# Reordering the splitting of the third and fourth projection weights, and their matmuls, in the opening normalisation phase

A Trainium2 kernel in Tile, reviewed for correctness before it was run.

## The reference

~~~python
import jax, jax.numpy as jnp
from jax import lax
import numpy as np
D_MODEL = 1024
BATCH = 1
SEQ = 512
DEPTH = 1
CHUNK = 64
QUERY_BLOCK = 128
HEAD_DIM = 64
SB_HEADS = 8
RW_HEADS = 8
BRANCH_WIDTH = 512
N_BRANCHES = 2
DECAY_LORA = 64
ICLR_LORA = 64
GATE_LORA = 160
D_FF = 2816
CONV_WIDTH = 3
NORM_EPS = 1e-6
GN_EPS = 64e-5
SB_COLS = 3 * BRANCH_WIDTH
RW_COLS = 3 * BRANCH_WIDTH + DECAY_LORA + ICLR_LORA + GATE_LORA
GATE_COLS = N_BRANCHES * D_MODEL
IN_COLS = SB_COLS + RW_COLS + GATE_COLS
kernel_name = "stickbreak_rwkv7_gated_hybrid"
def rmsnorm(x, g):
    x32 = x.astype(jnp.float32)
    y = x32 * lax.rsqrt(jnp.mean(x32 * x32, axis=-1, keepdims=True) + NORM_EPS) * g
    return y.astype(x.dtype)
def stick_breaking_attention(q, k, v):
    seq, dh = q.shape[2], q.shape[3]
    scale = dh ** -0.5
    outs = []
    for blk in range(seq // QUERY_BLOCK):
        q0 = blk * QUERY_BLOCK
        q1 = q0 + QUERY_BLOCK
        qb = q[:, :, q0:q1]
        kb = k[:, :, :q1]
        vb = v[:, :, :q1]
        z = jnp.einsum('bhqd,bhkd->bhqk', qb, kb) * scale
        t_pos = q0 + jnp.arange(QUERY_BLOCK)
        s_pos = jnp.arange(q1)
        strict = s_pos[None, :] < t_pos[:, None]
        log_keep = jnp.where(strict, jax.nn.log_sigmoid(-z), 0.0)
        after = lax.cumsum(log_keep, axis=3, reverse=True) - log_keep
        weights = jnp.where(strict, jnp.exp(jax.nn.log_sigmoid(z) + after), 0.0)
        outs.append(jnp.einsum('bhqk,bhkd->bhqd', weights, vb))
    return jnp.concatenate(outs, axis=2)
def token_shift(p, mu):
    prev = jnp.pad(p, ((0, 0), (1, 0), (0, 0)))[:, :-1]
    return p + (prev - p) * mu
def rwkv7_recurrence(r, w, k, v, a, b):
    bsz, _, h, n = r.shape
    def step(state, inp):
        r_t, w_t, k_t, v_t, a_t, b_t = inp
        sa = jnp.einsum('bhvk,bhk->bhv', state, a_t)
        state = (state * w_t[:, :, None, :] + sa[..., None] * b_t[:, :, None, :]
                 + v_t[..., None] * k_t[:, :, None, :])
        y = jnp.einsum('bhvk,bhk->bhv', state, r_t)
        return state, y
    xs = tuple(jnp.moveaxis(t, 1, 0) for t in (r, w, k, v, a, b))
    s0 = jnp.zeros((bsz, h, n, n), jnp.float32)
    _, ys = lax.scan(step, s0, xs)
    return jnp.moveaxis(ys, 0, 1)
def causal_depthwise_conv(u, w, bias):
    c = u.shape[-1]
    y = lax.conv_general_dilated(
        u, w[:, None, :].astype(u.dtype), window_strides=(1,),
        padding=[(CONV_WIDTH - 1, 0)], dimension_numbers=('NWC', 'WIO', 'NWC'),
        feature_group_count=c)
    return y + bias
def hybrid_layer(x, attn_norm_g, w_in, q_norm_g, k_norm_g, rwkv_shift_mu, decay_base, decay_up,
                 iclr_base, iclr_up, out_gate_up, key_k, key_a, bonus_rk, group_norm_w,
                 group_norm_b, branch_gate_b, w_branch, w_out, ffn_norm_g, w_ffn_up,
                 ffn_conv_w, ffn_conv_b, w_ffn_down):
    bsz, seq, _ = x.shape
    f32 = jnp.float32
    heads = lambda t: t.reshape(bsz, seq, -1, HEAD_DIM)
    h = rmsnorm(x, attn_norm_g)
    proj = h @ w_in
    p_sb, p_rw, p_gate = jnp.split(proj, [SB_COLS, SB_COLS + RW_COLS], axis=-1)
    q_sb, k_sb, v_sb = jnp.split(p_sb, 3, axis=-1)
    q_sb = rmsnorm(heads(q_sb), q_norm_g).astype(f32).transpose(0, 2, 1, 3)
    k_sb = rmsnorm(heads(k_sb), k_norm_g).astype(f32).transpose(0, 2, 1, 3)
    v_sb = heads(v_sb).astype(f32).transpose(0, 2, 1, 3)
    o_sb = stick_breaking_attention(q_sb, k_sb, v_sb)
    o_sb = o_sb.transpose(0, 2, 1, 3).reshape(bsz, seq, BRANCH_WIDTH).astype(x.dtype)
    xs = token_shift(p_rw, rwkv_shift_mu).astype(f32)
    c1 = BRANCH_WIDTH
    offs = [c1, 2 * c1, 3 * c1, 3 * c1 + DECAY_LORA, 3 * c1 + DECAY_LORA + ICLR_LORA]
    r, k, v, w_lo, a_lo, g_lo = jnp.split(xs, offs, axis=-1)
    w_log = -jax.nn.softplus(-(decay_base + jnp.tanh(w_lo) @ decay_up)) - 0.5
    decay = jnp.exp(-jnp.exp(w_log))
    iclr = jax.nn.sigmoid(iclr_base + a_lo @ iclr_up)
    gate = jax.nn.sigmoid(g_lo) @ out_gate_up
    kk = heads(k * key_k)
    kk = kk / jnp.maximum(jnp.linalg.norm(kk, axis=-1, keepdims=True), 1e-12)
    k = k * (1.0 + (iclr - 1.0) * key_a)
    rh, wh, kh, vh, ah = heads(r), heads(decay), heads(k), heads(v), heads(iclr)
    y = rwkv7_recurrence(rh, wh, kh, vh, -kk, kk * ah)
    mu = jnp.mean(y, axis=-1, keepdims=True)
    var = jnp.mean(jnp.square(y - mu), axis=-1, keepdims=True)
    y = ((y - mu) * lax.rsqrt(var + GN_EPS)).reshape(bsz, seq, BRANCH_WIDTH)
    y = y * group_norm_w + group_norm_b
    bonus = jnp.sum(rh * kh * bonus_rk, axis=-1, keepdims=True) * vh
    o_rw = ((y + bonus.reshape(bsz, seq, BRANCH_WIDTH)) * gate).astype(x.dtype)
    branches = jnp.stack([o_sb, o_rw], axis=2)
    up = jnp.einsum('bsnc,ncd->bsnd', branches, w_branch)
    gates = jax.nn.sigmoid(p_gate.reshape(bsz, seq, N_BRANCHES, D_MODEL) + branch_gate_b)
    mixed = jnp.sum(gates * up, axis=2)
    x = x + mixed @ w_out
    h2 = rmsnorm(x, ffn_norm_g)
    u = causal_depthwise_conv(h2 @ w_ffn_up, ffn_conv_w, ffn_conv_b)
    u_gate, u_val = jnp.split(u, 2, axis=-1)
    x = x + (jax.nn.silu(u_gate) * u_val) @ w_ffn_down
    return x
def setup_inputs(seed: int = 0) -> dict:
    key = jax.random.key(seed)
    ks = jax.random.split(key, 26)
    L = DEPTH
    def nrm(k, shape, scale):
        return scale * jax.random.normal(k, shape, jnp.float32)
    def gain(k, shape):
        return 1.0 + 0.02 * jax.random.normal(k, shape, jnp.float32)
    return {
        "x": jax.random.normal(ks[0], (BATCH, SEQ, D_MODEL), jnp.float32),
        "attn_norm_g": gain(ks[1], (L, D_MODEL)),
        "w_in": nrm(ks[2], (L, D_MODEL, IN_COLS), D_MODEL ** -0.5),
        "q_norm_g": gain(ks[3], (L, HEAD_DIM)),
        "k_norm_g": gain(ks[4], (L, HEAD_DIM)),
        "rwkv_shift_mu": jax.random.uniform(ks[5], (L, RW_COLS), jnp.float32),
        "decay_base": jax.random.uniform(ks[6], (L, BRANCH_WIDTH), jnp.float32, minval=-6.0, maxval=1.0),
        "decay_up": nrm(ks[7], (L, DECAY_LORA, BRANCH_WIDTH), 0.5 * DECAY_LORA ** -0.5),
        "iclr_base": jax.random.uniform(ks[8], (L, BRANCH_WIDTH), jnp.float32, minval=-1.0, maxval=1.0),
        "iclr_up": nrm(ks[9], (L, ICLR_LORA, BRANCH_WIDTH), 0.5 * ICLR_LORA ** -0.5),
        "out_gate_up": nrm(ks[10], (L, GATE_LORA, BRANCH_WIDTH), GATE_LORA ** -0.5),
        "key_k": 0.85 + 0.02 * jax.random.normal(ks[11], (L, BRANCH_WIDTH), jnp.float32),
        "key_a": gain(ks[12], (L, BRANCH_WIDTH)),
        "bonus_rk": nrm(ks[13], (L, RW_HEADS, HEAD_DIM), 0.1),
        "group_norm_w": gain(ks[14], (L, BRANCH_WIDTH)),
        "group_norm_b": nrm(ks[15], (L, BRANCH_WIDTH), 0.02),
        "branch_gate_b": nrm(ks[16], (L, N_BRANCHES, D_MODEL), 0.02),
        "w_branch": nrm(ks[17], (L, N_BRANCHES, BRANCH_WIDTH, D_MODEL), BRANCH_WIDTH ** -0.5),
        "w_out": nrm(ks[18], (L, D_MODEL, D_MODEL), D_MODEL ** -0.5),
        "ffn_norm_g": gain(ks[19], (L, D_MODEL)),
        "w_ffn_up": nrm(ks[20], (L, D_MODEL, 2 * D_FF), D_MODEL ** -0.5),
        "ffn_conv_w": nrm(ks[21], (L, CONV_WIDTH, 2 * D_FF), CONV_WIDTH ** -0.5),
        "ffn_conv_b": nrm(ks[22], (L, 2 * D_FF), 0.02),
        "w_ffn_down": nrm(ks[23], (L, D_FF, D_MODEL), D_FF ** -0.5),
    }
def reference(x, attn_norm_g, w_in, q_norm_g, k_norm_g, rwkv_shift_mu, decay_base, decay_up,
              iclr_base, iclr_up, out_gate_up, key_k, key_a, bonus_rk, group_norm_w,
              group_norm_b, branch_gate_b, w_branch, w_out, ffn_norm_g, w_ffn_up,
              ffn_conv_w, ffn_conv_b, w_ffn_down):
    for layer in range(DEPTH):
        x = hybrid_layer(
            x, attn_norm_g[layer], w_in[layer], q_norm_g[layer], k_norm_g[layer],
            rwkv_shift_mu[layer], decay_base[layer], decay_up[layer], iclr_base[layer],
            iclr_up[layer], out_gate_up[layer], key_k[layer], key_a[layer], bonus_rk[layer],
            group_norm_w[layer], group_norm_b[layer], branch_gate_b[layer], w_branch[layer],
            w_out[layer], ffn_norm_g[layer], w_ffn_up[layer], ffn_conv_w[layer],
            ffn_conv_b[layer], w_ffn_down[layer])
    return x
_drawn_inputs = setup_inputs
def setup_inputs(seed=0):
    import zlib
    import numpy as np
    out = dict(_drawn_inputs(seed))
    spreads = {}
    factors = {'attn_norm_g': 3.549,
     'q_norm_g': 200.0,
     'k_norm_g': 200.0,
     'decay_up': 7.688,
     'key_k': 200.0,
     'key_a': 8.0,
     'group_norm_w': 185.15,
     'group_norm_b': 191.933,
     'branch_gate_b': 8.0,
     'ffn_norm_g': 21.847,
     'ffn_conv_b': 22.493}
    for name, (base, spread) in spreads.items():
        noise = np.random.default_rng([zlib.crc32(name.encode()), seed]).standard_normal(out[name].shape)
        drawn = base * np.exp(spread * noise) if base else spread * noise
        out[name] = __import__('jax').numpy.asarray(drawn.astype(out[name].dtype))
    for name, factor in factors.items():
        out[name] = (out[name] * factor).astype(out[name].dtype)
    return out
~~~

## The kernel before

This version passed the check below.

Parts that the change does not touch are left out, as marked.

~~~python
import math
from contextlib import ExitStack
import concourse.bass as bass
import concourse.tile as tile
from concourse import mybir
from concourse._compat import with_exitstack
F32 = mybir.dt.float32
F32R = mybir.dt.float32r
BF16 = mybir.dt.bfloat16
AF = mybir.ActivationFunctionType
ALU = mybir.AluOpType
PSUM = bass.MemoryType.PSUM
DRAM = bass.MemoryType.DRAM
P = 128
D = 1024
T = 512
KT = D // P
BW = 512
DFF = 2816
NFF = DFF // P
SBC = 3 * BW
RWC = 3 * BW + 64 + 64 + 160
GOFF = SBC + RWC
CH = 64
NC = T // CH
GAM = math.exp(-0.5)
NORM_EPS = 1e-6
GN_EPS = 64e-5
NEG = -1.0e30
_SPEC = [("ag", 8), ("fg", 8), ("mu", 15), ("db", 4), ("ib", 4), ("keyk", 4), ("keya", 4), ("rk", 4),
         ("gw", 4), ("gb", 4), ("bg", 16), ("qg", 1), ("kg", 1),
         ("cw0", 44), ("cw1", 44), ("cw2", 44), ("cb", 44)]
VOFF = {}
# ... lines 34 to 37 left out
NVEC = _o
NVEC1 = VOFF["cw0"]
_ORDER = mybir.DependencyInfo(mybir.DependencyClass.NoSync, mybir.DependencyReason.DATA)
SET_LE = "natural_log_exp_and_others"
SET_SG = "sigmoid_and_others"
SET_SI = "silu_and_others"
@with_exitstack
def hybrid_block(ctx: ExitStack, tc: tile.TileContext, xT, w_in, vecs, decay_up, iclr_up, out_gate_up,
                 w_branch, w_out, w_up, w_down, out):
    nc = tc.nc
    V, A, G, PE = nc.vector, nc.scalar, nc.gpsimd, nc.tensor
    state = {"load": None, "members": [], "funcs": ()}
    def load_set(name, funcs):
        ld = A.preload_act_table_set(name)
        for m in state["members"]:
            tc.add_manual_dep(ld.ins, m.name, _ORDER, reason="table set order")
        state["load"], state["members"], state["funcs"] = ld, [], funcs
    def act(o, i, func, **kw):
        ins = A.activation(o, i, func, **kw)
        if func in (AF.Exp, AF.Ln, AF.Sigmoid, AF.Tanh, AF.Silu):
            assert func in state["funcs"], func
            tc.add_manual_dep(ins.ins, state["load"].ins.name, _ORDER, reason="table set order")
            state["members"].append(ins.ins)
        return ins
    load_set(SET_LE, (AF.Exp, AF.Ln))
    def f(ap):
        return ap.bitcast(F32)
    cpool = ctx.enter_context(tc.tile_pool(name="const", bufs=1))
    keep = ctx.enter_context(tc.tile_pool(name="keep", bufs=1))
    wpool = ctx.enter_context(tc.tile_pool(name="w", bufs=2))
    dram = ctx.enter_context(tc.tile_pool(name="dram", bufs=2, space=DRAM))
    gdram = ctx.enter_context(tc.tile_pool(name="gdram", bufs=1, space=DRAM))
    psd = ctx.enter_context(tc.tile_pool(name="psd", bufs=2, space=PSUM))
    vec = cpool.tile([P, NVEC1], F32, name="vec")
    none_ = cpool.tile([P, P], F32R, name="none")
    eps_n = cpool.tile([P, 1], F32, name="eps_n")
    V.memset(eps_n, NORM_EPS)
    def vcol(n, i=0, w=1):
        o = VOFF[n] + i
        return vec[:, o : o + w] if o < NVEC1 else state["vec2"][:, o - NVEC1 : o - NVEC1 + w]
    def after(ins, other):
        tc.add_manual_dep(ins.ins, other.ins.name, _ORDER, reason="order")
    def load_w(src, nk):
        raw = wpool.tile([P, KT, P], F32, tag="wraw", name="wraw")
        nc.sync.dma_start(raw[:, 0:nk], src.rearrange("(k p) c -> p k c", p=P))
        hi = wpool.tile([P, KT, P], F32R, tag="whi", name="whi")
        after(A.copy(hi[:, 0:nk], raw[:, 0:nk]), state["last"])
        w = (hi, [], raw)
        for _ in range(1 if nk <= 4 else 2):
            load_w2(w, nk)
        return w
    def load_w2(w, nk=KT):
# ... lines 90 to 92 left out
        lo = wpool.tile([P, 4, P], F32R, tag="wlo", name="wlo", bufs=4)
        if state.get("dma"):
            A.mul(lo[:, 0:n], f(hi[:, k0 : k0 + n]), -1.0)
            G.dma_start(lo[:, 0:n], raw[:, k0 : k0 + n], accum_op=ALU.add)
        else:
            V.tensor_tensor(lo[:, 0:n], raw[:, k0 : k0 + n], f(hi[:, k0 : k0 + n]), op=ALU.subtract)
        los.append(lo)
    def split(hi, lo, src):
        A.copy(hi, src)
        V.tensor_tensor(lo, src, f(hi), op=ALU.subtract)
    def mm1(ps, w, k, act, first, last):
        (ah, al), hi, lo = act, w[0][:, k], w[1][k // 4][:, k % 4]
        PE.matmul(ps, hi, ah, start=first, stop=False)
        PE.matmul(ps, hi, al, start=False, stop=False)
        PE.matmul(ps, lo, ah, start=False, stop=last)
    def mm3(ps, w, acts, first=True, last=True):
        for k, act_ in enumerate(acts):
            mm1(ps, w, k, act_, first and k == 0, last and k == len(acts) - 1)
    def bank(pool=None, tag="pd"):
        return (pool or psd).tile([P, T], F32, tag=tag, name=tag)
    hhi = keep.tile([P, KT, T], F32R, tag="hhi", name="hhi")
    hlo = keep.tile([P, KT, T], F32R, tag="hlo", name="hlo")
    h_acts = [(hhi[:, k], hlo[:, k]) for k in range(KT)]
    def f32r_pair(pool, tag):
        if tag == "wt":
            return tuple(pool.tile([P, T], F32R, tag=tag, name=tag + x, bufs=2) for x in "hl")
        return tuple(pool.tile([P, T], F32R, tag=tag + x, name=tag + x) for x in "hl")
# ... lines 120 to 122 left out
    def sumsq(ps, src, sq, pool, tag, **kw):
        hi, lo = f32r_pair(pool, tag)
        act(hi, src, AF.Square, **kw)
        act(sq, src, AF.Square, **kw)
        V.tensor_tensor(lo, sq, f(hi), op=ALU.subtract)
        blk2(ps, bor, hi, lo)
    def shift_evac(dst, ps, mi, rows=slice(0, P)):
        act(dst, ps, AF.Identity, scale=mu1[rows, mi : mi + 1])
        V.scalar_tensor_tensor(dst[:, 1:T], ps[:, 0 : T - 1], vcol("mu", mi)[rows], dst[:, 1:T],
                               op0=ALU.mult, op1=ALU.add)
    lup = [cpool.tile([P, BW], F32R, name=f"lup{j}") for j in range(2)]
    wl2 = [cpool.tile([P, T], F32R, name=f"wl2_{j}") for j in range(2)]
    ogu = f32r_pair(cpool, "ogu")
    gl0 = f32r_pair(cpool, "gl0")
    gl1 = cpool.tile([96, T], F32R, name="gl1")
    ogu1 = cpool.tile([96, BW], F32R, name="ogu1")
    TT = cpool.tile([P, NC, CH], F32, name="TT")
    XA = cpool.tile([P, NC, CH], F32, name="XA")
    wl1 = cpool.tile([P, T], F32R, name="wl1")
    klo = [cpool.tile([P, T], F32R, name=f"klo{h}") for h in range(2)]
    for h in range(2):
        G.memset(f(klo[h][64 - 64 * h : 128 - 64 * h]), 0.0)
    U1 = cpool.tile([P, NC, CH // 2], F32, name="U1")
# ... lines 146 to 148 left out
    psr = ph1.enter_context(tc.tile_pool(name="psr", bufs=3, space=PSUM))
    psz = ph1.enter_context(tc.tile_pool(name="psz", bufs=2, space=PSUM))
    pso = ph1.enter_context(tc.tile_pool(name="pso", bufs=1, space=PSUM))
    with tc.tile_pool(name="p0", bufs=1) as p0, \
            tc.manual_schedule(engines={mybir.EngineType.PE, mybir.EngineType.SP}):
        xt = p0.tile([P, KT, T], F32, name="xt")
        xv = xT.rearrange("(k p) t -> p k t", p=P)
        def wtiles():
            raw = wpool.tile([P, KT, P], F32, tag="wraw", name="wraw")
            return wpool.tile([P, KT, P], F32R, tag="whi", name="whi"), [], raw
        def wdma(w, c0, k0, k1):
            nc.sync.dma_start(w[2][:, k0:k1], w_in[k0 * P : k1 * P, c0 : c0 + P].rearrange("(k p) c -> p k c", p=P))
        w0, w1 = wtiles(), wtiles()
        w2, w3 = (tuple(p0.tile([P, KT, P], d, name=f"w{n}{x}") for x, d in (("h", F32R), ("l", F32R), ("r", F32)))
                  for n in (2, 3))
        A.dma_start(vec, vecs[:, 0:NVEC1])
        nc.sync.dma_start(xt[:, 0:1], xv[:, 0:1])
        wdma(w0, LR0, 0, 4)
        nc.sync.dma_start(xt[:, 1:2], xv[:, 1:2])
        wdma(w0, LR0, 4, 8)
        nc.sync.dma_start(xt[:, 2:4], xv[:, 2:4])
        wdma(w1, RW0 + BW, 0, 4)
        nc.sync.dma_start(xt[:, 4:6], xv[:, 4:6])
        wdma(w1, RW0 + BW, 4, 8)
        nc.sync.dma_start(xt[:, 6:8], xv[:, 6:8])
        wdma(w2, RW0, 0, 8)
        wdma(w3, RW0 + 2 * BW, 0, 8)
        lraw = [p0.tile([P, BW], F32, name=f"lraw{j}") for j in range(2)]
        for j, src in enumerate((decay_up, iclr_up)):
            for half in range(2):
                nc.sync.dma_start(lraw[j][64 * half : 64 * half + 64], src)
        tmpc = p0.tile([P, P], F32, name="tmpc")
        V.memset(tmpc, -1.0)
        V.tensor_copy(none_, tmpc)
        pl0, pn, pk0, pr0 = bank(psr, "pr"), bank(psr, "pr"), bank(), bank()
        pv0, rs = bank(psr, "pr"), bank(psz, "pz")
        sq = {}
        def first(w, ps, k, part):
            PE.matmul(ps, w[0][:, k], h_acts[k][part], start=(k + part == 0), stop=False)
        def second(w, ps, k):
            lo = w[1][k // 4][:, k % 4] if isinstance(w[1], list) else w[1][:, k]
            PE.matmul(ps, lo, hhi[:, k], start=False, stop=(k == KT - 1))
        LAG = 3
        for k in range(KT):
            if k % 4 == 0:
                A.copy(w0[0][:, k : k + 4], w0[2][:, k : k + 4])
            act(hhi[:, k], xt[:, k], AF.Identity, scale=vcol("ag", k))
            V.scalar_tensor_tensor(hlo[:, k], xt[:, k], vcol("ag", k), f(hhi[:, k]), op0=ALU.mult, op1=ALU.subtract)
            for part in range(2):
                first(w0, pl0, k, part)
            sq[k] = p0.tile([P, T], F32, name=f"sq{k}")
            sql = act(sq[k], xt[:, k], AF.Square)
            if k % 4:
                V.tensor_tensor(sq[k & 4], sq[k & 4], sq[k], op=ALU.add)
            if k % 4 == 3:
                A.copy(w1[0][:, k - 3 : k + 1], w1[2][:, k - 3 : k + 1])
            if k >= LAG:
                for part in range(2):
                    first(w1, pk0, k - LAG, part)
            if k % 4 == 3:
                PE.matmul(pn, f(none_), sq[k & 4], start=(k == 3), stop=(k == 7))
        for w in (w0, w1):
            load_w2(w)
            load_w2(w)
        for k in range(KT - LAG, KT):
            for part in range(2):
                first(w1, pk0, k, part)
        for k in range(KT):
            second(w0, pl0, k)
            second(w1, pk0, k)
        def parts(w, other):
            for k in (0, 4):
                after(A.copy(w[0][:, k : k + 4], w[2][:, k : k + 4]), other)
            for k in (0, 4):
                after(A.mul(w[1][:, k : k + 4], f(w[0][:, k : k + 4]), -1.0), other)
                G.dma_start(w[1][:, k : k + 4], w[2][:, k : k + 4], accum_op=ALU.add)
        parts(w2, sql)
        act(rs, pn, AF.Ln, scale=-1.0 / D, bias=eps_n)
        act(rs, rs, AF.Exp, scale=-0.5)
        rss = keep.tile([P, T], F32, tag="rs", name="rss")
        for k in range(KT + LAG):
            if k < KT:
                xn = p0.tile([P, T], F32, tag="xn", name="xn", bufs=3)
                V.scalar_tensor_tensor(xn, xt[:, k], vcol("ag", k), rs, op0=ALU.mult, op1=ALU.mult)
                state["last"] = A.copy(hhi[:, k], xn)
                (V if k % 2 else G).tensor_tensor(hlo[:, k], xn, f(hhi[:, k]), op=ALU.subtract)
                if k == 0:
                    parts(w3, state["last"])
                for w, ps in (w2, pr0), (w3, pv0):
                    for part in range(2):
                        first(w, ps, k, part)
            if k >= LAG:
                second(w2, pr0, k - LAG)
                second(w3, pv0, k - LAG)
        after(A.copy(rss, rs), state["last"])
        state["dma"] = True
        mu1 = cpool.tile([P, 15], F32, name="mu1")
        V.tensor_scalar(mu1, vcol("mu", 0, 15), -1.0, 1.0, op0=ALU.mult, op1=ALU.add)
        ndb = cpool.tile([P, 8], F32, name="ndb")
        V.tensor_scalar(ndb, vcol("db", 0, 8), -1.0, None, op0=ALU.mult)
        ka1 = cpool.tile([P, 4], F32, name="ka1")
        V.tensor_scalar(ka1, vcol("keya", 0, 4), -1.0, 1.0, op0=ALU.mult, op1=ALU.add)
        qg8 = cpool.tile([P, 1], F32, name="qg8")
        V.tensor_scalar(qg8, vcol("qg"), 0.125, None, op0=ALU.mult)
        wfirst = load_w(w_in[:, 0:P], KT)
        wal = p0.tile([P, T], F32, name="wal")
        ul = p0.tile([P, T], F32, name="ul")
        V.tensor_tensor(ul, pl0, rss, op=ALU.mult)
        shift_evac(wal, ul, 12)
        load_set(SET_SG, (AF.Sigmoid, AF.Tanh))
        after(state["load"], state["last"])
        act(wal[0:64], wal[0:64], AF.Tanh)
        for j in range(2):
            hr = slice(64 * j, 64 * j + 64)
            A.copy(wl2[j][hr], wal[hr])
            V.tensor_tensor(wl1[hr], wal[hr], f(wl2[j][hr]), op=ALU.subtract)
            A.copy(wl2[j][64 - 64 * j : 128 - 64 * j], wal[hr])
        load_set(SET_LE, (AF.Exp, AF.Ln))
        for j in range(2):
            hr, ho = slice(64 * j, 64 * j + 64), slice(64 - 64 * j, 128 - 64 * j)
            lt = p0.tile([P, BW], F32R, tag="lt", name="lt")
            after(A.copy(lt, lraw[j]), state["last"])
            V.tensor_tensor(lup[j][ho], lraw[j][ho], f(lt[ho]), op=ALU.subtract)
            after(A.copy(lup[j][hr], lraw[j][hr]), state["last"])
        ident = cpool.tile([P, P], F32, name="ident")
        bor = cpool.tile([P, P], F32R, name="bor")
        maskq = cpool.tile([P, P], F32, name="maskq")
        ntri = cpool.tile([P, P], F32R, name="ntri")
        idb = cpool.tile([P, P], BF16, name="idb")
        mskb = cpool.tile([P, P], BF16, name="mskb")
        one = cpool.tile([P, T], F32, name="one")
        eps_g = cpool.tile([P, 1], F32, name="eps_g")
        V.memset(eps_g, GN_EPS)
        G.memset(ident, 0.0)
        G.affine_select(out=ident, in_=ident, compare_op=ALU.not_equal, fill=1.0, base=0,
                        pattern=[[-1, P]], channel_multiplier=1)
        bo = p0.tile([P, P], F32, name="bo")
        V.memset(bo, 0.0)
        V.memset(bo[0:64, 0:64], 1.0)
        V.memset(bo[64:128, 64:128], 1.0)
        V.tensor_copy(bor, bo)
        V.memset(maskq, 1.0)
        for half in range(2):
            rows = slice(64 * half, 64 * half + 64)
            G.affine_select(out=maskq[rows, 0:64], in_=maskq[rows, 0:64], compare_op=ALU.is_ge, fill=0.0,
                            base=0, pattern=[[1, 64]], channel_multiplier=-1)
            G.affine_select(out=maskq[rows, 64:128], in_=maskq[rows, 64:128], compare_op=ALU.is_gt, fill=0.0,
                            base=0, pattern=[[1, 64]], channel_multiplier=-1)
        G.affine_select(out=tmpc, in_=tmpc, compare_op=ALU.is_ge, fill=0.0, base=0,
                        pattern=[[-1, P]], channel_multiplier=1)
        V.tensor_copy(ntri, tmpc)
        V.tensor_copy(idb, ident)
        mz = p0.tile([P, P], F32, name="mz")
        V.memset(mz, 0.0)
        G.affine_select(out=mz, in_=mz, compare_op=ALU.is_gt, fill=NEG, base=0,
                        pattern=[[1, P]], channel_multiplier=-1)
        V.tensor_copy(mskb, mz)
        G.memset(TT, 0.0)
        V.memset(one, 1.0)
        V.memset(one[:, 0:T:CH], 0.0)
    o_sb = [gdram.tile([P, T], F32, name=f"osb{i}") for i in range(4)]
    o_rw = []
    atp = ph1.enter_context(tc.tile_pool(name="at", bufs=1, reuse_waits="tile"))
    rwp = ph1.enter_context(tc.tile_pool(name="rw", bufs=1, reuse_waits="tile"))
    N = rwp.tile([P, 32, 32], F32, name="N")
    U = rwp.tile([P, 8, 32], F32, name="U")
    tm = rwp.tile([P, 80], F32, name="tm")
    og_ = rwp.tile([P, BW], F32, tag="Y", name="og_")
    nc.sync.dma_start(og_, out_gate_up[0:128])
    A.copy(ogu[0], og_)
    G.tensor_tensor(ogu[1], og_, f(ogu[0]), op=ALU.subtract)
    og_ = rwp.tile([P, BW], F32, tag="LV", name="og_")
    for g in range(3):
        nc.sync.dma_start(og_[32 * g : 32 * g + 32], out_gate_up[128:160])
    A.copy(ogu1, og_[0:96])
    G.tensor_tensor(ogu1[32:64], og_[32:64], f(ogu1[32:64]), op=ALU.subtract)
    def tmp(i):
        return rwp.tile([P, T], F32, tag=f"t{i}", name=f"t{i}")
# ... lines 327 to 330 left out
    HROWS = ((slice(0, 64), slice(64, 128)), (slice(64, 128), slice(0, 64)))
    RD = [dict() for _ in range(4)]
    AD = [dict() for _ in range(4)]
    def evac_rw(p, which, ps, by=None):
        if by is not None:
            u = rwp.tile([P, T], F32, tag="u", name="u")
            V.tensor_tensor(u, ps, by, op=ALU.mult)
            ps = u
        RD[p][which] = rwp.tile([P, T], F32, tag="x" + which, name="x" + which)
        shift_evac(RD[p][which], ps, 4 * "rkv".index(which) + p)
    def evac_at(p, which, ps):
        if which == "v":
            t_ = atp.tile([P, T], F32, tag="e", name="vT", bufs=3)
        else:
            t_ = atp.tile([P, T], F32, tag="raw" + which, name="raw" + which)
        A.copy(t_, ps)
        AD[p][which] = t_
    def evac_gl(g, ps):
        u = rwp.tile([P, T], F32, tag="u", name="u")
        n = 32 if g is gl1 else P
        g_ = u[0:n]
        if n < P:
            A.copy(g_, ps[n : 2 * n])
            V.tensor_tensor(g_, g_, ps[0:n], op=ALU.add)
        y = atp.tile([P, T], F32, tag="gs", name="gy")[0:n]
        shift_evac(y, ps if n == P else g_, 13 if n == P else 14, slice(0, n))
        act(g_, y, AF.Abs)
        act(g_, g_, AF.Exp, scale=-1.0)
        act(g_, g_, AF.Ln, bias=1.0)
        V.scalar_tensor_tensor(y, y, 0.0, g_, op0=ALU.min, op1=ALU.subtract)
        if n == P:
            his, lo = gl0[0:1], gl0[1]
        else:
            his, lo = (gl1[0:32], gl1[32:64]), gl1[64:96]
        for hi in his:
            act(hi, y, AF.Exp)
        act(g_, y, AF.Exp)
        V.tensor_tensor(lo, g_, f(his[0]), op=ALU.subtract)
    def rw_stream(p):
        d = RD[p]
# ... lines 371 to 374 left out
        for j, bn in ((0, "db"), (1, "ib")):
# ... lines 376 to 379 left out
            e = tmp(2 + j)
            act(e, pl, AF.Abs, bias=vcol(bn, p))
            act(e, e, AF.Exp, scale=-1.0)
            act(e, e, AF.Ln, bias=1.0)
            V.scalar_tensor_tensor(e, pl, ndb[:, 4 * j + p : 4 * j + p + 1], e, op0=ALU.min, op1=ALU.subtract)
            act(e, e, AF.Exp, bias=vcol(bn, p))
            sic.append(e)
            yield (427, LAT["lup"][p])
# ... lines 388 to 390 left out
        fx = tmp(1)
        V.tensor_tensor(fx, c, s, op=ALU.subtract)
        GC = rwp.tile([P, NC, 1], F32, tag="GC", name="GC", bufs=3)
        act(GC, c3(c)[:, :, 0:1], AF.Exp, scale=-GAM)
# ... lines 395 to 398 left out
        sh, sl = f32r_pair(rwp, "sl")
        act(sh, k, AF.Square, scale=vcol("keyk", p))
        act(kk, k, AF.Square, scale=vcol("keyk", p))
        V.tensor_tensor(sl, kk, f(sh), op=ALU.subtract)
        yield ("lat", LAT["sq"][p])
        pn = rbank()
# ... lines 405 to 408 left out
        act(kk, kk, AF.Exp, scale=-0.5)
        V.scalar_tensor_tensor(kk, k, vcol("keyk", p), kk, op0=ALU.mult, op1=ALU.mult)
        yield (427, 0)
        yield ("after", f"r{p}")
# ... lines 413 to 416 left out
        ARV = rwp.tile([P, NC, 3, CH], F32, tag="ARV", name="ARV", bufs=2)
        for h, (hr, _) in enumerate(HROWS):
            A.copy(ARV[hr, :, 2 - h, :], c3(d["v"])[hr])
        BK = rwp.tile([P, NC, 2, CH], F32, tag="BK", name="BK", bufs=1)
        Rp = ARV[:, :, 0, :]
# ... lines 422 to 428 left out
        for h in range(2):
            hr = HROWS[h][0]
            V.tensor_tensor(BK[hr, :, h, :], c3(kk)[hr], e3[hr], op=ALU.mult)
        V.tensor_scalar(ic, ic, vcol("keya", p), ka1[:, p : p + 1], op0=ALU.mult, op1=ALU.add)
        V.tensor_tensor(k, k, ic, op=ALU.mult)
        for h in range(2):
            hr = HROWS[h][0]
            V.tensor_tensor(BK[hr, :, 1 - h, :], c3(k)[hr], e3[hr], op=ALU.mult)
        V.tensor_tensor(Rp, Rp, c3(r), op=ALU.mult)
        V.scalar_tensor_tensor(k, r, vcol("rk", p), k, op0=ALU.mult, op1=ALU.mult)
        yield ("lock", "sl")
        rh, rl = f32r_pair(rwp, "sl")
# ... lines 441 to 445 left out
        rkb = keep.tile([P, T], F32, tag=f"orw{p % 2}", name="rkb")
# ... lines 447 to 449 left out
        sc = dram.tile([2, 2, 8, 32, 32], F32, tag="sc", name="sc")
        QAs = []
        for hf in range(2):
            QA = rwp.tile([P, 4, 2, 256], F32, tag="QA", name="QA", bufs=4)
            QAs.append(QA)
            for c2 in range(2):
# ... lines 456 to 471 left out
                for h in range(2):
                    A.copy(QA[:, 2 * c2 : 2 * c2 + 2, h].rearrange("p j (s n) -> p j s n", s=4)[:, :, 0:4:3],
                           pp[h][:, 256:512].rearrange("p (j s n) -> p j s n", j=2, s=2))
                yield (1400, LAT["st1"][p])
            for h, (hr, ho) in enumerate(HROWS):
# ... lines 477 to 481 left out
                vs = rwp.tile([P, 4, 1], F32, tag="vs", name="vs", bufs=2)[ho]
                V.tensor_reduce(vs, vv, axis=mybir.AxisListType.X, op=ALU.add)
                G.tensor_scalar(vs, vs, 1.0 / CH, None, op0=ALU.mult)
                G.tensor_tensor(vv, vv, vs.broadcast_to([64, 4, CH]), op=ALU.subtract)
        for g in range(4):
            nc.sync.dma_start(N[32 * g : 32 * g + 32], sc.rearrange("b h q i t -> (b h q) i t"))
# ... lines 488 to 498 left out
        su = dram.tile([2, 16, 32, 32], F32, tag="su", name="su")
        st = dram.tile([16, 32, 4, 8], F32, tag="st", name="st")
# ... lines 501 to 523 left out
        for ch in range(NC):
            for h, (hr, ho) in enumerate(HROWS):
                QA = QAs[ch // 4]
# ... lines 527 to 530 left out
        LV = rwp.tile([P, NC, CH], F32, tag="LV", name="LV")
        A.copy(LV, c3(pl))
        yield (530, LAT["pl"][p])
        pu = rbank()
# ... lines 535 to 553 left out
        Y = rwp.tile([P, T], F32, tag="Y", name="Y")
        Z = None
        for ch in range(NC):
# ... lines 557 to 566 left out
            V.tensor_copy(QA[0:64, ci, 0, 192:256], pu[0:64, 0:CH])
            A.copy(QA[64:128, ci, 1, 192:256], pu[64:128, 0:CH])
            yield (340 if ch == 0 else 430, LAT["hop"][p])
            if ch < NC - 1:
                pS = rbank()
# ... lines 572 to 574 left out
                Zn = rwp.tile([P, CH], F32, tag="S", name="Z", bufs=2)
                if ch == 0:
                    V.tensor_copy(Zn, pS[:, 0:64])
                else:
                    V.scalar_tensor_tensor(Zn, Z, GC[:, ch], pS[:, 0:64], op0=ALU.mult, op1=ALU.add)
                Z = Zn
            if ch == 0:
                py = rbank()
            for h in range(2):
                PE.matmul(py[64 * h : 64 * h + 64, 0:64], QA[:, ci, h, 192:256], QA[:, ci, h, 64:128],
                          start=(ch == 0), stop=True, skip_group_check=True)
            A.copy(Y[:, ch * CH : (ch + 1) * CH], py[:, 0:64])
            yield (460, LAT["state"][p])
        yield ("set", f"back{p}")
        rv = rwp.tile([P, T], F32, tag="LV", name="rv")
# ... lines 590 to 592 left out
        act(rv, Y, AF.Square)
        V.tensor_tensor(sl, rv, f(sh), op=ALU.subtract)
        yield ("lat", LAT["gn"][p])
        pv = rbank()
# ... lines 597 to 599 left out
        act(rv, rv, AF.Exp, scale=-0.5)
        V.scalar_tensor_tensor(Y, Y, vcol("gw", p), rv, op0=ALU.mult, op1=ALU.mult)
        V.scalar_tensor_tensor(Y, Y, vcol("gb", p), rkb, op0=ALU.add, op1=ALU.add)
        yield (427, 0)
        yield ("after", "gl0")
# ... lines 605 to 611 left out
        if p < 2:
            o_rw[p] = gdram.tile([P, T], F32, name=f"orw{p}")
            A.dma_start(o_rw[p], rkb)
        yield (860, 0)
    def att_stream(p):
        a = AD[p]
        for which, g in (("q", qg8), ("k", vcol("kg"))):
            yield ("after", f"a{which}{p}")
            raw = a[which]
            sq = atp.tile([P, T], F32, tag="e", name="sq", bufs=3)
            sh, sl = f32r_pair(atp, "wt")
            act(sh, raw, AF.Square)
            act(sq, raw, AF.Square)
            V.tensor_tensor(sl, sq, f(sh), op=ALU.subtract)
            yield ("lat", LAT["sq_a"][p])
            pn = rbank()
# ... lines 628 to 632 left out
            for h in range(2):
                hr, ho = slice(64 * h, 64 * h + 64), slice(64 - 64 * h, 128 - 64 * h)
                t_ = atp.tile([P, T], F32R, tag=f"{which}{h}", name=f"{which}{h}")
                A.copy(t_[hr], raw[hr])
                if which == "q":
                    V.tensor_tensor(t_[ho], raw[hr], f(t_[hr]), op=ALU.subtract)
                else:
                    A.copy(t_[ho], raw[hr])
                    V.tensor_tensor(klo[h][hr], raw[hr], f(t_[hr]), op=ALU.subtract)
                st2.append(t_)
            a[which + "2"] = st2
# ... lines 644 to 649 left out
        vt = [atp.tile([P, 4, P], F32R, tag=t_, name="vt") for t_ in ("rawk", "rawq")]
        pt3 = pt.rearrange("p (b n) -> p b n", b=4)
        for h, (hr, ho) in enumerate(HROWS):
            A.copy(vt[h][:, :, hr], pt3[:, :, hr])
            V.tensor_tensor(vt[h][:, :, ho], pt3[:, :, hr], f(vt[h][:, :, hr]), op=ALU.subtract)
        yield (430, LAT["vt"][p])
        q2, k2 = a["q2"], a["k2"]
        jobs = [(h, j) for h in range(2) for j in range(3, -1, -1)]
        st = {}
        def scores(h, j):
# ... lines 660 to 664 left out
            e = atp.tile([P, T], F32, tag="e", name="e", bufs=3)
# ... lines 666 to 669 left out
            sp = [atp.tile([P, n if j % 2 else T], F32R, tag=f"sp{x}{j if j % 2 else 0}", name=f"sp{x}{j}")[:, 0:n]
# ... lines 671 to 674 left out
            elif j > 0:
                G.tensor_tensor(e[:, P:n], e[:, P:n], st[h, j + 1]["e"][:, 0 : n - P], op=ALU.add)
                ac = [atp.tile([P, 3 * P], F32R, tag=f"ac{x}", name=f"ac{x}")[:, 0:n] for x in "hl"]
                G.tensor_copy(ac[0], e[:, 0:n])
                G.tensor_tensor(ac[1], e[:, 0:n], f(ac[0]), op=ALU.subtract)
            else:
                ac = None
            st[h, j] = dict(z=z, sp=sp, ac=ac, e=e)
            return n * 0.84 + 60
        def weights(h, j):
# ... lines 685 to 687 left out
            if j < 3:
                for part in st[h, j + 1]["ac"]:
                    PE.matmul(z[:, P:n], none_, part, start=False, stop=True, skip_group_check=True)
                    cost += max(60, (n - P) * 0.42)
            for part in sp:
                PE.matmul(z[:, 0:n], ntri, part, start=False, stop=True, skip_group_check=True)
                cost += max(60, n * 0.42)
            w = atp.tile([P, T], F32, tag="e", name="w", bufs=3)
            wh, wl = f32r_pair(atp, "wt")
            act(wh[:, 0:n], z[:, 0:n], AF.Exp)
            act(w[:, 0:n], z[:, 0:n], AF.Exp)
            V.tensor_tensor(wl[:, 0:n], w[:, 0:n], f(wh[:, 0:n]), op=ALU.subtract)
            st[h, j]["w"] = wh, wl
            return cost
        def values(h, j):
# ... lines 703 to 709 left out
            if j == 0:
                if h == 0:
                    st["ot"] = atp.tile([P, T], F32, tag="q0", name="ot")
                ot = st["ot"]
                A.copy(ot[hr], po[ho])
                V.tensor_tensor(ot[hr], ot[hr], po[hr], op=ALU.add)
            return 2 * n * 0.42
# ... lines 717 to 740 left out
    def evac_gate(c, b, ps):
        g = atp.tile([P, T], F32, tag="gs", name="gs", bufs=1)
        A.copy(g, ps)
        gd = gdram.tile([P, T], F32, name=f"gd{c}_{b}")
        A.dma_start(gd, g)
        gates[c, b] = gd
    def load_gl(c0):
        raw = wpool.tile([P, KT, P], F32, tag="wraw", name="wraw")
        nc.sync.dma_start(raw[:, :, 0:32], w_in[:, c0 : c0 + 32].rearrange("(k p) c -> p k c", p=P))
        hi = wpool.tile([P, KT, P], F32R, tag="whi", name="whi")
        A.copy(hi[:, :, 0:32], raw[:, :, 0:32])
        G.tensor_tensor(hi[:, :, 32:64], raw[:, :, 0:32], f(hi[:, :, 0:32]), op=ALU.subtract)
        return hi, None, raw
    def dense_stream():
# ... lines 755 to 774 left out
        evac_rw(0, "k", pk0, by=rss)
        evac_rw(0, "r", pr0)
        evac_rw(0, "v", pv0)
        for w in "krv":
            yield ("set", w + "0", LAT["k0"])
# ... lines 780 to 783 left out
        while cur:
# ... lines 785 to 789 left out
            if cur:
                nxt = load_gl(cur[0]) if cur[3] == "gl1" else load_w(w_in[:, cur[0] : cur[0] + P], KT)
            ps = bank()
            if name == "gl1":
                for k in range(KT):
                    PE.matmul(ps[0:64], w[0][:, k, 0:64], hhi[:, k], start=(k == 0), stop=False, skip_group_check=True)
                    PE.matmul(ps[0:32], w[0][:, k, 0:32], hlo[:, k], start=False, stop=(k == KT - 1),
                              skip_group_check=True)
                    yield (435, 0)
            else:
                todo = [(w[0][:, k], a) for k in range(KT) for a in h_acts[k]]
                todo += [(w[1][k // 4][:, k % 4], h_acts[k][0]) for k in range(KT)]
# ... lines 802 to 809 left out
    NGATE = 13
    FULL, SHORT = 0.65, 450
    LAT = dict(evac=5520, ahead=11059, k0=4000, gl0=1, gl1=2, att0=(1332, 762, 1125, 1575),
# ... lines 813 to 815 left out
               solve=(46500, 49755, 50000, 50000), sq=(2447, 1872, 3786, 557), sq_a=(1958, 1741, 1565, 328),
               st1=(717, 868, 792, 329), state=(645, 294, 596, 250), u1=(924, 1406, 2870, 2870),
               val=(959, 312, 2839, 264), vt=(1605, 1360, 1452, 2145), w=(780, 1501, 1265, 1026),
               x=(998, 814, 570, 793))
    def interleave(streams):
# ... lines 821 to 826 left out
        while live:
            clock["now"] = now
            pick = None
            for s_ in live:
                if s_[2] is not None and s_[2] in events:
                    s_[1], s_[2] = max(s_[1], events.pop(s_[2]) if s_[2][0] == "lock" else events[s_[2]]), None
            ready = [s_ for s_ in live if s_[2] is None and s_[1] <= now]
            dn = [s_ for s_ in ready if s_[0].__name__ == "dense_stream"]
# ... lines 835 to 856 left out
            elif y[0] == "set":
                events[y[1]] = now + (y[2] if len(y) > 2 else 0.0)
            else:
                now += y[0]
                pick[1] = now + y[1]
# ... lines 862 to 867 left out
    ph1.close()
    state["dma"] = False
    load_set(SET_SG, (AF.Sigmoid, AF.Tanh))
    late = ctx.enter_context(tc.tile_pool(name="late", bufs=1, reuse_waits="tile"))
    state["vec2"] = late.tile([P, NVEC - NVEC1], F32, name="vec2")
    A.dma_start(state["vec2"], vecs[:, NVEC1:])
    ph2 = ExitStack()
    psf = ctx.enter_context(tc.tile_pool(name="psf", bufs=5, space=PSUM, reuse_waits="tile"))
    p2 = ph2.enter_context(tc.tile_pool(name="p2", bufs=1, reuse_waits="tile"))
    oh = p2.tile([P, 8, T], F32R, name="oh")
    ol = p2.tile([P, 8, T], F32R, name="ol")
    for i, t_ in enumerate(o_sb + o_rw):
        if i < 6:
            os_ = p2.tile([P, T], F32, tag="os", name="os", bufs=6)
# ... lines 882 to 884 left out
    mh = p2.tile([P, KT, T], F32R, name="mh")
    ml = p2.tile([P, KT, T], F32R, name="ml")
    for c in sorted(range(KT), key=lambda c: (c, 0) in gates):
        terms = []
        for b in range(2):
            g = p2.tile([P, T], F32, tag="g", name="g", bufs=5)
            if (c, b) in gates:
                nc.sync.dma_start(g, gates[c, b])
                act(g, g, AF.Sigmoid, bias=vcol("bg", b * KT + c))
            else:
                w = load_w(w_in[:, GOFF + b * D + c * P : GOFF + b * D + (c + 1) * P], KT)
                pg = bank(psf, "pf")
                mm3(pg, w, h_acts)
                act(g, pg, AF.Sigmoid, bias=vcol("bg", b * KT + c))
            terms.append(g)
        for b, g in enumerate(terms):
# ... lines 901 to 908 left out
    x2 = [late.tile([P, T], F32, name=f"x2_{i}") for i in range(5)]
    x2 += [keep.tile([P, T], F32, tag=t_, name="x2_" + t_) for t_ in ("rs", "orw0", "orw1")]
    h2h = keep.tile([P, KT, T], F32R, tag="hhi", name="h2h")
    h2l = keep.tile([P, KT, T], F32R, tag="hlo", name="h2l")
    for c in range(KT):
        xr = p2.tile([P, T], F32, tag="xr", name="xr", bufs=2)
# ... lines 915 to 919 left out
        xg = p2.tile([P, T], F32, tag="xg", name="xg", bufs=2)
        act(xg, x2[c], AF.Identity, scale=vcol("fg", c))
        split(h2h[:, c], h2l[:, c], xg)
        if c == 0:
            rs2 = late.tile([P, T], F32, name="rs2")
            act(rs2, x2[c], AF.Square)
        else:
            sq = p2.tile([P, T], F32, tag="sq", name="sq", bufs=2)
# ... lines 928 to 931 left out
    p3 = ctx.enter_context(tc.tile_pool(name="p3", bufs=2))
    dh = p3.tile([P, NFF, T], F32R, name="dh", bufs=1)
    dl = p3.tile([P, NFF, T], F32R, name="dl", bufs=1)
    for b in range(NFF):
        cv = []
        for j in range(2):
# ... lines 938 to 947 left out
            u = p3.tile([P, T], F32, tag="u", name="u")
            V.tensor_tensor(u, ps, rs2, op=ALU.mult)
            c_ = p3.tile([P, T], F32, tag=f"cv{j}", name=f"cv{j}")
            act(c_, u, AF.Identity, scale=vcol("cw2", blk), bias=vcol("cb", blk))
            V.scalar_tensor_tensor(c_[:, 1:T], u[:, 0 : T - 1], vcol("cw1", blk), c_[:, 1:T],
                                   op0=ALU.mult, op1=ALU.add)
            V.scalar_tensor_tensor(c_[:, 2:T], u[:, 0 : T - 2], vcol("cw0", blk), c_[:, 2:T],
                                   op0=ALU.mult, op1=ALU.add)
            cv.append(c_)
# ... lines 957 to 959 left out
    for c in range(KT):
        ps = bank(psf, "pf")
        for k0 in range(0, NFF, KT):
            nk = min(KT, NFF - k0)
            w = load_w(w_down[k0 * P : (k0 + nk) * P, c * P : (c + 1) * P], nk)
            mm3(ps, w, [(dh[:, k0 + k], dl[:, k0 + k]) for k in range(nk)], first=(k0 == 0), last=(k0 + nk == NFF))
        V.tensor_tensor(x2[c], ps, x2[c], op=ALU.add)
        nc.sync.dma_start(out[c * P : (c + 1) * P], x2[c])
def _layout(inp):
# ... lines 969 to 976 left out
    cols = {"ag": col(g("attn_norm_g"), 8), "fg": col(g("ffn_norm_g"), 8), "mu": col(mu_p, 15),
# ... lines 978 to 981 left out
            "qg": np.tile(g("q_norm_g"), 2)[:, None], "kg": np.tile(g("k_norm_g"), 2)[:, None]}
# ... lines 983 to 986 left out
def kernel(**inputs):
# ... lines 988 to 992 left out
    for name, a in _layout(inputs).items():
        a = np.ascontiguousarray(a)
        arrays[f"in_{name}"] = a
        args[name] = nc.dram_tensor(f"in_{name}", a.shape, mybir.dt.from_np(a.dtype), kind="ExternalInput").ap()
    args["out"] = nc.dram_tensor("out_T", (D, T), F32, kind="ExternalOutput").ap()
# ... lines 998 to 1002 left out
~~~

## The change

The opening phase splits each f32 weight block into a rounded high part and a residual low part, and multiplies both against the split activations. The change separates that work into `first_parts` (high copies) and `second_parts` (negated copy plus accumulating DMA). The scalar engine can then issue the normalised activation copies early, and the `w3` work is spread over later trips. The low-part matmuls of `w3` move behind the loop, so that its accumulating DMAs have more time to land before the tensor engine needs them.

~~~diff
--- before.py
+++ after.py
@@ -215,32 +215,38 @@
                 first(w1, pk0, k, part)
         for k in range(KT):
             second(w0, pl0, k)
             second(w1, pk0, k)
-        def parts(w, other):
+        def first_parts(w, other):
             for k in (0, 4):
                 after(A.copy(w[0][:, k : k + 4], w[2][:, k : k + 4]), other)
+        def second_parts(w, other):
             for k in (0, 4):
                 after(A.mul(w[1][:, k : k + 4], f(w[0][:, k : k + 4]), -1.0), other)
                 G.dma_start(w[1][:, k : k + 4], w[2][:, k : k + 4], accum_op=ALU.add)
-        parts(w2, sql)
+        first_parts(w2, sql)
+        second_parts(w2, sql)
         act(rs, pn, AF.Ln, scale=-1.0 / D, bias=eps_n)
         act(rs, rs, AF.Exp, scale=-0.5)
         rss = keep.tile([P, T], F32, tag="rs", name="rss")
-        for k in range(KT + LAG):
-            if k < KT:
-                xn = p0.tile([P, T], F32, tag="xn", name="xn", bufs=3)
-                V.scalar_tensor_tensor(xn, xt[:, k], vcol("ag", k), rs, op0=ALU.mult, op1=ALU.mult)
-                state["last"] = A.copy(hhi[:, k], xn)
-                (V if k % 2 else G).tensor_tensor(hlo[:, k], xn, f(hhi[:, k]), op=ALU.subtract)
-                if k == 0:
-                    parts(w3, state["last"])
-                for w, ps in (w2, pr0), (w3, pv0):
-                    for part in range(2):
-                        first(w, ps, k, part)
+        for k in range(KT):
+            xn = p0.tile([P, T], F32, tag="xn", name="xn", bufs=3)
+            V.scalar_tensor_tensor(xn, xt[:, k], vcol("ag", k), rs, op0=ALU.mult, op1=ALU.mult)
+            state["last"] = A.copy(hhi[:, k], xn)
+            (V if k % 2 else G).tensor_tensor(hlo[:, k], xn, f(hhi[:, k]), op=ALU.subtract)
+            if k == 1:
+                first_parts(w3, state["last"])
+            if k == 3:
+                second_parts(w3, state["last"])
+            for w, ps in (w2, pr0), (w3, pv0):
+                for part in range(2):
+                    first(w, ps, k, part)
             if k >= LAG:
                 second(w2, pr0, k - LAG)
-                second(w3, pv0, k - LAG)
+        for k in range(KT - LAG, KT):
+            second(w2, pr0, k)
+        for k in range(KT):
+            second(w3, pv0, k)
         after(A.copy(rss, rs), state["last"])
         state["dma"] = True
         mu1 = cpool.tile([P, 15], F32, name="mu1")
         V.tensor_scalar(mu1, vcol("mu", 0, 15), -1.0, 1.0, op0=ALU.mult, op1=ALU.add)
~~~

## The check

The check is the build for the chip, then a run in the instruction-level simulator with its race detector on. The run must end, and the outputs must be finite and agree with the reference within bounds. The ways it can end:

A. it passes
B. a data race: two accesses to the same memory (SBUF, PSUM or DRAM) that nothing orders, a PSUM bank conflict among them
C. a semaphore race: a wait that different increments can meet, or an increment or clear that is not ordered with a wait and can change what the wait sees
D. deadlock or hang: instructions wait on each other for ever, whether the build finds the cycle, the simulator stops, or the run times out
E. NaN or inf turns up in an output or on the way
F. wrong values: finite, but they differ from the reference by more than the check allows
G. a read of memory that was never written or still holds another tile's data, or an access out of bounds
H. the build refuses the kernel: no space, an operand or instruction that the hardware rules do not allow, or a check of the builder such as low-precision accumulation
I. the chip stops the program with an error

## The review, before the run

**Writer and reader of `w3[0]`, trip by trip.** This is the riskiest place. `w3` is three fresh tiles of `p0`: high, low and raw. `wdma(w3, RW0 + 2 * BW, 0, 8)` writes only `w3[2]`, the raw tile. The only writer of `w3[0]` is the `A.copy` in `first_parts`.

- Before the change, `parts(w3, state["last"])` stood under `if k == 0:`, ahead of the matmuls of that trip.
- Now the call is under `if k == 1: first_parts(w3, state["last"])`.
- The loop `for w, ps in (w2, pr0), (w3, pv0):` still runs on every trip, including k = 0.
- Trip 0 therefore issues `first(w3, pv0, 0, 0)` and `first(w3, pv0, 0, 1)`. Both take `w[0][:, 0]` as the stationary operand.
- No instruction traced so far has written that column block. The copy of blocks 0..3 is traced one trip later.

Tile draws dependencies from the order of the code. It sees a read with no earlier writer, then a write, so the only edge it can draw makes the copy wait for the two matmuls. Nothing makes the matmuls wait for the copy. PE is also under `tc.manual_schedule`, so its order is the written one; it is the edge that keeps the reads ahead of the copy.

A tile receives its slot at its first write, so these reads come before the tile has a proper slot. If they reach the simulator, the bytes are unwritten and filled with NaN. The first of the two matmuls has `start=True`, so all 128 × 512 elements of `pv0` would become NaN. Every later accumulation keeps them, and `evac_rw(0, "v", pv0)` passes them into the recurrence. The earliest fault is the unwritten read itself.

**`w2`.** `first_parts(w2, sql)` and `second_parts(w2, sql)` both precede the loop, as the old `parts(w2, sql)` did. Safe.

**`w3[1]`.** `second_parts` at k = 3 writes `-hi` and then accumulates raw by DMA. Its source `w3[0]` was fully copied at k = 1. All readers, `second(w3, pv0, k)`, now stand after the loop. Safe.

**Counts into the banks.**
- `pr0` gets 16 `first` matmuls. Its `second` matmuls are 0..4 in the loop (k = 3..7) and 5..7 after it, eight in all, with stop at 7.
- `pv0` gets 16 `first` matmuls and eight `second` matmuls after the loop.
- Each has one start, at k + part = 0. The groups are in separate banks: psr 3, psz 2, psd 2 and pso 1 make eight, unchanged.

**Activations.** `hhi[:, k]` and `hlo[:, k]` are written ahead of the matmuls of their trip. The later `second(w3, …)` only reads `hhi` later, and `hhi` is not rewritten until `h2h`. `xn` keeps three buffers, read by the copy and the subtract of the same trip.

**Cycles.** The `w3` copy waits for the trip-1 activation copy, and for the trip-0 matmuls through the write-after-read edge. As data those matmuls need only `hhi[:, 0]`, `hlo[:, 0]` and bank `pv0`, and PE's written order puts them behind earlier matmuls, none of which needs the `w3` copy. No cycle follows. The accumulating DMAs on the GpSimd queue wait only for their `A.mul` and the raw load.

**Races.** Tile still generates the semaphores, and the reversed pair is ordered as read before write. The wrong order is therefore not a race.

**Operands and numerics.** Shapes, dtypes and engines are unchanged. With correct inputs, moving the low terms of `pv0` to the end changes only the summation order.

**Least trust:** the guard `if k == 1` for `first_parts(w3, …)` beside the unguarded `first(w3, pv0, k, part)` at k = 0.

Chances: A 2%, B 2%, C 1%, D 4%, E 14%, F 2%, G 68%, H 6%, I 1%.

Forecast: G.

## The result

The version read memory that it had not written, or went out of bounds.

~~~text
RuntimeError: Attempt to read data for sbuf tensor w3h_118 (id: 35) accessed memory that's uninitialized
~~~

## The repair

A later version passed the same check. Against the failing version:

~~~diff
--- before.py
+++ after.py
@@ -231,23 +231,28 @@
         for k in range(KT):
             xn = p0.tile([P, T], F32, tag="xn", name="xn", bufs=3)
             V.scalar_tensor_tensor(xn, xt[:, k], vcol("ag", k), rs, op0=ALU.mult, op1=ALU.mult)
             state["last"] = A.copy(hhi[:, k], xn)
             (V if k % 2 else G).tensor_tensor(hlo[:, k], xn, f(hhi[:, k]), op=ALU.subtract)
             if k == 1:
                 first_parts(w3, state["last"])
             if k == 3:
                 second_parts(w3, state["last"])
-            for w, ps in (w2, pr0), (w3, pv0):
+            for part in range(2):
+                first(w2, pr0, k, part)
+            if k >= 2:
                 for part in range(2):
-                    first(w, ps, k, part)
+                    first(w3, pv0, k - 2, part)
             if k >= LAG:
                 second(w2, pr0, k - LAG)
+        for k in range(KT - 2, KT):
+            for part in range(2):
+                first(w3, pv0, k, part)
         for k in range(KT - LAG, KT):
             second(w2, pr0, k)
         for k in range(KT):
             second(w3, pv0, k)
         after(A.copy(rss, rs), state["last"])
         state["dma"] = True
         mu1 = cpool.tile([P, 15], F32, name="mu1")
         V.tensor_scalar(mu1, vcol("mu", 0, 15), -1.0, 1.0, op0=ALU.mult, op1=ALU.add)
         ndb = cpool.tile([P, 8], F32, name="ndb")
~~~

## Why

**The fault.** `w3` is three fresh `p0` tiles. The name pattern `f"w{n}{x}"` with n = 3 and x = "h" gives `w3h`, the high part `w3[0]`, which is the tensor in the message. Its only writer in the code shown is the `A.copy(w[0][:, k : k + 4], w[2][:, k : k + 4])` in `first_parts`. The load `wdma(w3, RW0 + 2 * BW, 0, 8)` fills only the raw tile `w3[2]`.

The failing version calls that writer under `if k == 1:`. Its reader stays unguarded in the same loop: `for w, ps in (w2, pr0), (w3, pv0):` calls `first(w, ps, k, part)` on every trip. In code order:

1. Trip 0 issues two matmuls of `first(w2, pr0, 0, part)`. Block 0 of `w2[0]` was copied before the loop.
2. Trip 0 then issues two matmuls of `first(w3, pv0, 0, part)`, both with `w3[0][:, 0]` as the stationary operand. Nothing has written it.
3. Trip 1 issues `first_parts(w3, state["last"])`, which copies blocks 0..3 and 4..7.
4. Trip 1 then issues `first(w3, pv0, 1, part)`. From here on every `w3[0]` block has a writer ahead of its reader.

So exactly two matmuls, both on block 0, read without a writer. Tile derives dependencies from code order. For a read followed by a write it can only make the copy wait for the matmuls. That edge leaves the reads ahead of the copy, and PE, under `tc.manual_schedule`, issues its instructions in written order. The result is the refusal "Attempt to read data for sbuf tensor w3h_118 (id: 35) accessed memory that's uninitialized".

In the version before the change, `parts(w3, state["last"])` stood under `if k == 0:`, ahead of the matmuls of that trip. Delaying the copy by one trip, while leaving the reader where it was, made the fault.

**The repair.** Two lines remove it: `if k >= 2:` and `first(w3, pv0, k - 2, part)`. The first read of `w3[0][:, 0]` is now issued in trip 2, after the trip-1 copy in code order, so Tile has a write to make the read wait for. Trips 2..7 cover blocks 0..5. The new trailing loop `for k in range(KT - 2, KT):` adds blocks 6 and 7, without which two blocks would be missing from the sum.

The bank `pv0` still gets 16 `first` matmuls and eight `second` matmuls. `start=(k + part == 0)` still falls on the first one issued, and `stop=(k == KT - 1)` on the last. Each high block is multiplied against both activation parts and each low block against the high part, all after their writes in code order, so this is a cure and not a way round the check.

Writing the `w2` calls as a separate `for part in range(2)` only splits the old combined loop; `w2` was never at fault. The positions of `first_parts` at k = 1 and `second_parts` at k = 3 are unchanged.

A lag of one trip would already place the copy before the reader, because `first_parts` stands ahead of the matmuls in trip 1. Calling `first_parts(w3, …)` at k = 0 would do the same. Both are not run.

**Not settled.** The message names the tensor but not the instruction. That the first of the two block-0 matmuls stopped the run is read from the code. The message also does not show how Tile placed a tile whose first access is a read.

## On a chip

It would do harm: the two trip-0 matmuls would multiply by whatever bytes lay in that SBUF place, and `pv0`, hence the value projection of the recurrence, would be wrong unless those bytes happened to be right. This rests on the order of reads and writes in the code; nothing shown says what unwritten SBUF holds on a chip, and the NaN filling belongs to the simulator.

## The review in hindsight

The review named the cause and the letter. The deciding step was to ask who writes `w3[0]` and to put trip 0 beside trip 1: "No instruction traced so far has written that column block. The copy of blocks 0..3 is traced one trip later." It also saw that Tile could not mend the order, since the only edge available runs from the matmuls to the copy, and it used this to set aside a race and a cycle.

One step was left loose. "A tile receives its slot at its first write, so these reads come before the tile has a proper slot" is stated without working out what the build does with such a read. That leaves open whether the build or the simulator would object; the printed message does not spell it out either. The path of NaN through `pv0` was rightly put second to the read itself.

## What to carry to other kernels

When a change moves the preparation of an operand to a later loop trip, list every reader of that operand and count the first trip on which each one runs. A reader left ahead of the first write in code order reads unwritten or stale memory, and a framework that orders accesses by code order will keep it that way, because it sees a read followed by a write. If the reader is delayed as well, check that the write of each block it reads stands ahead of it in code order, within the trip too, add a trailing loop for the blocks left over, and recount the start, the stop and the number of matmuls in the accumulation.
